# A change to a kernel

A Trainium2 kernel in raw Bass. Each change is traced through the code before it is run; then its result is given, and at the end why.

## The inputs

From the reference program:

~~~python
D_MODEL = 1024
BATCH = 1
SEQ = 512
DEPTH = 2
GRID_W = 64
CTX_LEN = 256
HEAD_DIM = 64
ROPE_BASE = 10000.0
EPS = 1e-6
NEG_INF = -1e30
ATTN_SCALE = HEAD_DIM ** -0.5
Q_BLOCK = 128
CHUNK = 128
A_GROUPS = 4
A_GROUP_DIM = 128
A_WIDTH = A_GROUPS * A_GROUP_DIM
B_HEADS = 4
B_QK_WIDTH = 2 * B_HEADS * HEAD_DIM
B_V_DIM = 2 * HEAD_DIM
B_V_WIDTH = B_HEADS * B_V_DIM
KV_START = 2 * A_WIDTH + B_QK_WIDTH
EVEN_IN = 2 * A_WIDTH + 2 * B_QK_WIDTH + B_V_WIDTH
EVEN_OUT = A_WIDTH + B_V_WIDTH
C_HEADS = 16
C_KV_HEADS = 4
C_GROUP = C_HEADS // C_KV_HEADS
WINDOW = 128
C_Q_WIDTH = C_HEADS * HEAD_DIM
C_KV_WIDTH = C_KV_HEADS * HEAD_DIM
C_IN = C_Q_WIDTH + 2 * C_KV_WIDTH
FFN_HIDDEN = ((8 * D_MODEL + 3 * 256 - 1) // (3 * 256)) * 256
N_EVEN = (DEPTH + 1) // 2
N_ODD = DEPTH // 2
N_MIXERS = 2
EXPAND = 2
D_INNER = EXPAND * D_MODEL
HG_HEAD_DIM = 128
HG_HEADS = D_INNER // HG_HEAD_DIM
HG_CHUNK = 32
N_HG_LAYERS = (DEPTH + 1) // 2
MLA_NOPE_DIM = 128
MLA_ROPE_DIM = 64
def setup_inputs(seed=0):
    out = dict(first_inputs(seed))
    for name, value in second_inputs(seed + 1).items():
        if name != "x":
            out[name + "_2"] = value
    return out
def setup_inputs(seed=0):
    import zlib
    import numpy as np
    out = dict(_drawn_inputs(seed))
    spreads = {}
    factors = {'norm1_g': 8.0,
     'norm2_g': 6.494,
     'sgu_b': 3.498,
     'diff_lq1': 200.0,
     'diff_lk1': 4.092,
     'diff_lq2': 4.177,
     'diff_subln_g': 8.0,
     'odd_sink': 8.0,
     'final_g': 2.7,
     'mla_qa_norm_2': 3.384,
     'ada_b_2': 3.043}
    for name, (base, spread) in spreads.items():
        noise = np.random.default_rng([zlib.crc32(name.encode()), seed]).standard_normal(out[name].shape)
        drawn = base * np.exp(spread * noise) if base else spread * noise
        out[name] = __import__('jax').numpy.asarray(drawn.astype(out[name].dtype))
    for name, factor in factors.items():
        out[name] = (out[name] * factor).astype(out[name].dtype)
    return out
~~~

## The kernel

This version passes the check below. Parts that the changes do not touch are left out, as marked.

~~~python
from contextlib import ExitStack
import math
import concourse.bass as bass
from concourse import mybir
F32 = mybir.dt.float32
F32R = mybir.dt.float32r
U8 = mybir.dt.uint8
BF16 = mybir.dt.bfloat16
ALU = mybir.AluOpType
ACT = mybir.ActivationFunctionType
AX_X = mybir.AxisListType.X
P = 128
# ... lines 13 to 15 left out
T = LAT + CTX
NT = T // P
# ... lines 18 to 24 left out
HEADS = 16
# ... lines 26 to 56 left out
    at, out = 0, {}
# ... lines 58 to 63 left out
SPLIT_A, _ = starts([s for s in PLAN_A if s[0] in SPLIT_STAGES])
# ... lines 65 to 71 left out
def build(nc, streamA, streamB, streamC, x_in, ctx2_in, smalls_in, consts_in, lvl_in, sgu_in, out):
    with ExitStack() as ctx:
# ... lines 74 to 76 left out
        def sem(name):
            if name not in sems:
                sems[name] = ctx.enter_context(nc.semaphore(name))
            return sems[name]
# ... lines 81 to 104 left out
        ps = ctx.enter_context(nc.psum_tensor("ps", [P, 8, 512], F32))
        psf = ps[:].rearrange("p b n -> p (b n)")
# ... lines 107 to 124 left out
        def flat(ap):
            return ap.rearrange("p a t -> p (a t)")
# ... lines 127 to 159 left out
        E.update(mix=E["vT"], pTc=E["vvT"][:, 0:2 * CTX].rearrange("p (a b) -> p a b", b=CTX), osq=sq[:, 0, :], ro=sq[:, 1, :],
                 lam=esm[:, 0:8], lstd=esm[:, 8:14], mv=esm[:, 14:26].rearrange("p (a b) -> p a b", b=2),
                 bst=esm[:, 26:62].rearrange("p (a b) -> p a b", b=6))
        E.update(q=(ringA[:, RA - 1, 0:T], E["q"]), k=(rstd[:], E["k"]))
# ... lines 164 to 175 left out
        H = dict(og=tk(HEADS // 2, T), S=tk(2, T), ql=tk(2, T), kl=tk(4, T))
        og_low_at = 16 * T
        H.update(vT=tk(T), A=rstd[:].rearrange("p (n c) -> p n c", c=P))
        HP = [dict(q=tk(T), z=tk(T), P=tk(2, T), k=tk(2, T), v=tk(NT, P)) for _ in range(2)]
        H["og_low"] = arena[:, og_low_at:og_low_at + HEADS // 2 * T].rearrange("p (a t) -> p a t", t=T)
# ... lines 181 to 184 left out
        MP = [dict(qp=tk(LAT), qph=tk(LAT), q=tk(LAT), qh=tk(LAT), z=tk(LAT), wv=tk(P)) for _ in range(2)]
# ... lines 186 to 188 left out
        M.update(tmp=rb[:, 4096:4608], oc=rb[:, 4608:5120])
# ... lines 190 to 194 left out
        M.update(qsq=pTf[:, 0:2 * LAT].rearrange("p (a b) -> p a b", b=LAT), kvsq=pTf[:, 1024:1024 + T],
                 root=st[:, 40:40 + QT + NT])
# ... lines 197 to 203 left out
                 ("norm_pre", 0, "sc", "sh", T), ("norm_post", 0, None, "gt", T),
                 ("norm_pre", 1, "sc", "sh", T), ("norm_post", 1, None, "gt", LAT)]
        MODULATED = [0, 1, 2, 3, 5, 7]
        SPLIT = [0, 1, 2, 3, 5]
        SPILL = {1: T, 2: LAT, 3: LAT, 5: LAT}
        SPILLS = list(SPILL)
        FROM_PRODUCT = {1: "even_out", 2: "ffn_out0", 3: "odd_out", 4: "ffn_out1", 6: "hg_out", 8: "mla_out"}
        SUMMED = [0, *FROM_PRODUCT]
        ADDED = {n: (DC - 2) * i for i, n in enumerate(SUMMED)}
        FREE_AT, STATS_AT = {}, {}
        free_at = stats_at = 0
        for n in range(len(NORMS)):
            if n in FROM_PRODUCT:
                FREE_AT[FROM_PRODUCT[n]] = free_at
                free_at += 4 + DC
            stats_at += 1 if n in SUMMED else DC
            STATS_AT[n] = stats_at
        X_AT = {5: 0, 7: DC, 9: 2 * DC}
        def high_slot(name, s):
            return (s + 3) % RA if name == "mla_out" else s
        def out_slot(name, k):
            return (k + 2) // 2 if OUT[name] == HC and k >= 2 else k if OUT[name] == HC else k // 2
        def out_block(name, k):
            return 0 if OUT[name] == HC and k < 2 else k % 2
        def out_ring(name, p, width):
            if name in ("hg_out", "mla_out"):
                ring = arena_r[:, 18432:18432 + 8 * T].rearrange("p (c t) -> p c t", t=T)
            else:
                ring = a_r
            return ring[:, 2 * (p % 4), 0:width], ring[:, 2 * (p % 4) + 1, 0:width]
        def out_ring_free(name, p):
            g, k = divmod(p - 4, OUT[name])
            return readA_after(name, g, out_slot(name, k))
        def out_done(name, c):
            return 6 * list(OUT).index(name) + 3 * (c // 4) + c % 4 + 1
        def product_free(name, slots, c):
            return FREE_AT[name] + slots + c + 1
        x_out = [sem("x_out_first"), sem("x_out_second")]
        inv = st[:, 32:32 + NT]
        def stat_cols(n):
            return ps[:, 5, 0:NORMS[n][4] // P]
# ... lines 245 to 250 stand in the diff
            at = (d * 5 + i) * P
            return sq[:].rearrange("p a t -> p (a t)")[:, at:at + P]
        def one_col(ap, g, j):
            return ap.rearrange("p (g j) -> p g j", j=4)[:, bass.ds(g, 1), j]
        block = ctx.enter_context(nc.Block())
        @block.sync
        def _(sp):
            groupsA = streamA.rearrange("(g s) p n -> g s p n", s=RA)
            groupsB = streamB.rearrange("(g s) p n -> g s p n", s=RB)
            groupsC = streamC.rearrange("(g s) p n -> g s p n", s=RC)
            def load_A(g, s):
                sp.wait_ge(readA, g * RA + s + 1)
                sp.dma_start(ringA[:, s, :], groupsA[bass.ds(g, 1), s].rearrange("a p n -> (a p) n")) \
                    .then_inc(landedA[s], 16)
            def load_B(g, s):
                sp.wait_ge(readB, g * RB + s + 1)
                sp.dma_start(ringB[:, s, :], groupsB[bass.ds(g, 1), s].rearrange("a p n -> (a p) n")) \
                    .then_inc(landedB[s], 16)
            def load_C(g, after=1):
                for t in range(RC):
                    if after:
                        sp.wait_ge(sem("readC"), (g - after) * RC + t + 1)
                    sp.dma_start(ringC[:, t].rearrange("p k n -> p (k n)"),
                                 groupsC[bass.ds(g, 1), t].rearrange("a p n -> (a p) n")).then_inc(landedC[t], 16)
            def load_C_aside(g):
                if g > 1:
                    sp.wait_ge(sem("readC"), (g - 1) * RC)
                for t in range(RC):
                    sp.dma_start(aside[:, t].rearrange("p k n -> p (k n)"), groupsC[g, t]).then_inc(sem("aside_in"), 16)
            def stream_A(name):
                first = START_A[name] // RA
                with sp.Fori(first, first + COUNT[name][0] * COUNT[name][1] // RA) as g:
                    for s in range(RA):
                        load_A(g, s)
            sp.dma_start(smalls[:], smalls_in).then_inc(sem("smalls_in"), 16)
            load_C(0, None)
            sp.dma_start(x[:], x_in).then_inc(sem("x_in"), 16)
            sp.dma_start(consts[:], consts_in).then_inc(sem("consts_in"), 16)
            load_C_aside(1)
            load_C(2, 2)
            load_C_aside(3)
# ... lines 292 to 336 left out
            sp.dma_start(H["og_low"], og_dram).then_inc(sem("og_back"), 16)
# ... lines 338 to 381 left out
        def _(pe):
            pe.sem_inc(readA, RA)
            pe.sem_inc(readB, RB)
            def product(ring, slot, src, bank, width, kc=DC, k0=0, start=True, stop=True, m=P, w0=0):
                for k in range(kc):
                    for t0, tn, half in pieces(width):
                        mm = nc.tensor.matmul(ps[0:m, bank + half, 0:tn], ring[:, slot, w0 + k * P:w0 + k * P + m],
# ... lines 389 to 391 left out
            def split_product(ring_r, slot, high_r, high_slot, bank, width, ks=range(DC), ready=None):
                for k in ks:
                    w = slice(k * P, (k + 1) * P)
                    if ready is not None:
                        pe.wait_ge(sem("a_ready"), ready + k + 1)
                    for i, (wk, src) in enumerate(((high_r[:, high_slot, w], x_r), (high_r[:, high_slot, w], a_r),
                                                   (ring_r[:, slot, w], x_r))):
                        for t0, tn, half in pieces(width):
                            t = slice(t0, t0 + tn)
                            mm = nc.tensor.matmul(ps[:, bank + half, 0:tn], wk, src[:, k, t], start=k == 0 and i == 0,
                                                  stop=k == DC - 1 and i == 2)
                return mm
            def split_product_A(name, g, s, bank, width, n, ks=range(DC)):
                if ks[0] == 0:
                    pe.wait_ge(sem("splitA"), splitA_after(name, g, s))
                mm = split_product(ringA_r, s, ringB_r, s, bank, width, ks, a_before(n) if s == 0 else None)
                if ks[-1] == DC - 1:
                    mm.then_inc(readA, 1)
            def split_product_B(name, g, s, bank, n, ks=range(DC)):
                if ks[0] == 0:
                    pe.wait_ge(sem("splitB"), splitB_after(name, g, s))
                mm = split_product(ringB_r, s, ringA_r, s % RH, bank, T, ks, a_before(n) if s == 0 else None)
                if ks[-1] == DC - 1:
                    mm.then_inc(readB, 1)
            def norm_stats(n):
# ... lines 417 to 438 left out
                for t in range(width // P):
                    mm = nc.tensor.transpose(rstd_ps(slice(t * P, (t + 1) * P)), inv[:, t:t + 1].broadcast_to([P, P]), ident)
# ... lines 441 to 443 left out
            def ada_rows(group, vec, bank=None, ring=ringC):
# ... lines 445 to 449 left out
                parts = [(5, 256, 0, 256), (7, 256, 256, 256)] if bank is None else [(bank, 0, 0, 512)]
# ... lines 451 to 458 left out
            def ada_fold(group, bank, col, buf=0):
                pe.wait_ge(sem("ada_copied"), group + 1)
                for c in range(4):
                    mm = nc.tensor.matmul(ps[:, bank, col + 2 * c:col + 2 * c + 2], rows[:, buf, c * P:(c + 1) * P], C("fold"),
                                          start=True, stop=True)
                mm.then_inc(sem("ada_sum"), 1)
            def out_product(name, width):
                nk, last_slot = OUT[name], COUNT[name][1] - 1
                for g in range(2):
                    def block(k, n):
# ... lines 469 to 471 left out
                        for i, (w, src) in enumerate(((w_high, high), (w_high, low), (w_low, high))):
                            for t0, tn, half in pieces(width):
                                t = slice(t0, t0 + tn)
# ... lines 475 to 526 left out
            def even():
                name = "even"
                first, second, whole = range(DC // 2), range(DC // 2, DC), range(DC)
                rows = [slice(half * HEAD, (half + 1) * HEAD) for half in range(2)]
                def group(g):
                    q, k = E["q"][g % 2], E["k"][g % 2]
                    def tile(s, bank, ks=whole):
                        split_product_B(name, g, s, bank, 0, ks)
                    def ahead(s, t0, tn, ks):
                        if t0 == 0 and ks[0] == 0:
                            pe.wait_ge(sem("splitB"), splitB_after(name, g + 1, s))
                        t = slice(t0, t0 + tn)
                        for j in ks:
                            w = slice(j * P, (j + 1) * P)
# ... lines 541 to 658 left out
            def odd():
# ... lines 660 to 665 left out
                def rotate(src, bank):
                    nc.tensor.matmul(ps[:, bank, :], C("rot128"), src, start=True, stop=True).then_inc(sem("od_rot"), 1)
                def values_to_tokens(bank):
                    for n in range(NT):
                        mm = nc.tensor.transpose(ps[:, bank, n * HEAD:(n + 1) * HEAD], O["vT"][0:HEAD, n * P:(n + 1) * P],
# ... lines 671 to 677 left out
                def piece(g, s, t0, tn, bank, ks):
                    if ks[0] == 0 and t0 == 0:
                        pe.wait_ge(sem("splitA"), splitA_after(name, g, s))
                    for k in ks:
                        w, t = slice(k * P, (k + 1) * P), slice(t0, t0 + tn)
                        for i, (wk, src) in enumerate(((ringB_r[:, s, w], x_r), (ringB_r[:, s, w], a_r), (ringA_r[:, s, w], x_r))):
                            mm = nc.tensor.matmul(ps[:, bank, 0:tn], wk, src[:, k, t], start=k == 0 and i == 0,
# ... lines 685 to 729 left out
                def scores(U):
# ... lines 731 to 737 left out
                    halves = [slice(0, HEAD), slice(HEAD, P)]
# ... lines 739 to 764 left out
                    g, hp, qt, lo, hi, w = window(U)
                    keys = list(range(lo, hi)) + [QT, QT + 1]
                    pe.wait_ge(sem("od_pt"), 2 * U + 2)
                    if U % 8 == 0:
                        pe.wait_ge(sem("od_cp"), copied(g + 1))
                    for n, key in enumerate(keys):
                        for h in range(2):
                            mm = nc.tensor.matmul(ps[h * HEAD:(h + 1) * HEAD, 5, P:2 * P], O["vtok"][g % 2][:, key, :],
                                                  O["pT"][:, h, n * P:(n + 1) * P], start=n == 0, stop=n == len(keys) - 1,
                                                  skip_group_check=True)
                    mm.then_inc(sem("od_pv"), 1)
                pe.wait_ge(sem("od_band"), 1)
                scores(0)
                for U in range(32):
                    g, u = divmod(U, 8)
                    if U < 31:
                        scores(U + 1)
                    for h in range(2):
                        turn(U, h)
                        if g < 3:
                            ahead(g + 1, u, h)
                    values(U)
                pe.wait_ge(sem("source_ready"), 3)
            def hgrn():
                def tile(h, s, bank, ks=range(DC)):
                    split_product_B("hg", h, s, bank, 5, ks)
                def values_to_tokens(h):
                    pe.wait_ge(sem("hg_vT"), h + 1)
                    for n in range(NT):
                        mm = nc.tensor.transpose(psf[:, 1024 + n * P:1024 + (n + 1) * P], H["vT"][:, n * P:(n + 1) * P], ident)
                    mm.then_inc(sem("hg_vtr"), 1)
                def pairs(h, i):
                    p = i % 2
                    pe.wait_ge(sem("hg_lvl"), h * LEVELS + i + 1)
                    if i >= 2:
                        pe.wait_ge(sem("hg_sel"), h * LEVELS + i - 1)
                    for n in range(NT):
                        for r in ((0, P),) if i == LEVELS - 1 else ((0, HEAD), (HEAD, P)):
                            at, t = 2048 + 1024 * p + n * P + r[0], slice(n * P + r[0], n * P + r[1])
                            mm = nc.tensor.matmul(psf[r[0]:r[1], at:at + r[1] - r[0]], H["kl"][:, 2 + p, t], H["ql"][:, p, t],
                                                  start=True, stop=True)
                    mm.then_inc(sem("hg_A"), 1)
# ... lines 807 to 812 stand in the diff
                    pe.wait_ge(sem("hg_ksum"), h + 1)
                    for n in range(NT):
                        mm = nc.tensor.matmul(psf[:, 2048 + n * P:2048 + (n + 1) * P], H["kl"][:, 0, n * P:(n + 1) * P],
                                              HP[e]["q"][:, n * P:(n + 1) * P], start=True, stop=True)
                    mm.then_inc(sem("hg_diag"), 1)
                    if follow:
                        tile(nxt, 1, 2, second)
                    pe.wait_ge(sem("hg_init"), h + 1)
                    pairs(h, 0)
                    pairs(h, 1)
                    if follow:
                        pe.wait_ge(sem("hg_q"), nxt + 1)
                        tile(nxt, 2, 0, first)
                    pairs(h, 2)
                    if follow:
                        tile(nxt, 2, 0, second)
                        values_to_tokens(nxt)
                    pairs(h, 3)
                    if follow:
                        pe.wait_ge(sem("hg_v"), nxt + 1)
                        tile(nxt, 3, 2, first)
                    pairs(h, 4)
                    if follow:
                        tile(nxt, 3, 2, second)
                    pairs(h, 5)
                    if follow:
                        pe.wait_ge(sem("hg_gate"), nxt * 2 + 1)
                        tile(nxt, 4, 0, first)
                    pairs(h, 6)
                    if follow:
                        tile(nxt, 4, 0, second[0:2])
                    for d in range(2):
                        if d == 1:
                            pe.wait_ge(sem("hg_sel"), (h + 1) * LEVELS)
# ... lines 847 to 853 stand in the diff
                    if follow:
# ... lines 855 to 866 stand in the diff
                                         start=n % 4 == 0, stop=False, skip_group_check=True)
                    for d in range(2):
                        for i, n in enumerate(CHUNKS[d][1:]):
                            pe.wait_ge(sem(f"hg_state{d}"), h * 5 + i + 1)
                            mm = nc.tensor.matmul(psf[:, 3072 + n * P:3072 + (n + 1) * P],
                                                  H["kl"][:, 2 * d, n * P:(n + 1) * P], state(d, i), start=False,
                                                  stop=d == 1 and n in (0, 4), skip_group_check=True)
                    mm.then_inc(sem("hg_o"), 1)
                    if follow:
                        pe.wait_ge(sem("hg_z"), nxt + 1)
                    if ahead:
                        tile(nxt + 1, 0, 0)
                    pe.wait_ge(sem("hg_on"), h + 1)
                    for n in range(NT):
                        t = slice(n * P, (n + 1) * P)
                        mm = nc.tensor.transpose(psf[:, 2048 + t.start:2048 + t.stop], H["kl"][:, 1, t], ident)
                    mm.then_inc(sem("hg_oT"), 1)
                for k in range(DC):
                    tile(0, 0, 0, [k])
                    tile(0, 1, 2, [k])
                tile(0, 2, 4)
                values_to_tokens(0)
                tile(0, 3, 6)
                pe.wait_ge(sem("hg_q"), 1)
                tile(0, 4, 0)
                pe.wait_ge(sem("hg_z"), 1)
                tile(1, 0, 0)
                with pe.Fori(0, HEADS // 2 - 1) as g:
                    for e in range(2):
                        step(g * 2 + e, e, True, True)
                step(HEADS - 2, 0, True, False)
                step(HEADS - 1, 1, False, False)
                pe.wait_ge(sem("source_ready"), 5)
            def mla():
                name = "mla_low"
                for s in range(2):
                    pe.wait_ge(landedA[s], landedA_at(name, 0, s))
                for k in range(DC):
                    pe.wait_ge(sem("a_ready"), a_before(7) + k + 1)
                    for s in range(2):
                        mm = nc.tensor.matmul(ps[:, s, :], ringA[:, s, k * P:(k + 1) * P], a[:, k, 0:LAT],
                                              start=k == 0, stop=k == DC - 1)
# ... lines 909 to 927 left out
                def queries(w_high, w_low):
                    for k in range(2):
                        w = slice(k * P, (k + 1) * P)
# ... lines 931 to 962 left out
                def scores(h, e, at):
                    B = MP[e]
# ... lines 965 to 968 left out
                    for j in range(2):
                        u = slice((at + j) * P, (at + j + 1) * P)
                        for t0, tn, half in pieces(T):
                            t = slice(t0, t0 + tn)
                            three(ps[:, 2 * j + half, 0:tn], rounded(B["qh"][:, u]), rounded(B["q"][:, u]),
                                  rounded(M["kvah"][:, t]), rounded(M["kva"][:, t]), True, False)
                    for t0, tn, half in pieces(T):
                        t = slice(t0, t0 + tn)
                        for i, (q, k) in enumerate((("qph", "kpeh"), ("qph", "kpe"), ("qp", "kpeh"))):
                            for j in range(2):
                                r, u = slice(j * HEAD, (j + 1) * HEAD), slice((at + j) * P, (at + j + 1) * P)
                                mm = nc.tensor.matmul(ps[:, 2 * j + half, 0:tn], rounded(B[q][r, u]), rounded(M[k][r, t]),
# ... lines 981 to 985 left out
                def step(h, e, follow):
# ... lines 987 to 1017 left out
                    for half in range(2):
                        pe.wait_ge(sem("ml_pl"), h * 4 + 2 * half + 2)
                        u = slice(half * CTX, (half + 1) * CTX)
# ... lines 1021 to 1095 left out
        def _(act):
            def ada_copy(group, bank=None, buf=0, folded=None):
# ... lines 1098 to 1100 left out
                if bank is None:
                    dst, src = rows[:, buf, :].rearrange("p (h n) -> p h n", h=2), ps[:, 5:8:2, 256:512]
                else:
                    dst, src = rows[:, buf, :], ps[:, bank, :]
                nc.scalar.activation(dst, src, ACT.Copy).then_inc(sem("ada_copied"), 1)
# ... lines 1106 to 1147 left out
            def norm_bias(n):
                if n in MODULATED:
                    m = MODULATED.index(n)
                    shift = MOD[NORMS[n][3], NORMS[n][1]]
                    for c in range(DC):
# ... lines 1153 to 1155 left out
                        for t0, tn, v in pieces(NORMS[n][4]):
                            t = slice(t0, t0 + tn)
# ... lines 1158 to 1175 left out
            def out_high(name, p, src):
# ... lines 1177 to 1180 left out
                nc.scalar.activation(out_ring(name, p, chunk.shape[-1])[0], chunk, ACT.Copy).then_inc(sem("out_high"), 1)
            def even():
                def group(g):
                    follow = g < 3
                    def evacuate(s, bank, dst, fn):
                        act.wait_ge(readB, readB_after("even", g, s))
                        to = E[dst][0] if s < 2 else E[dst]
                        nc.scalar.activation(to, psf[:, bank * 512:bank * 512 + T], fn).then_inc(sem("ev_" + dst.rstrip("T")), 1)
                    def ahead(s, t0, tn):
# ... lines 1190 to 1194 left out
                        nc.scalar.activation(E[dst][1 - g % 2][:, t0:t0 + tn], ps[:, 3, 0:tn], ACT.Copy).then_inc(sem("ev_" + dst), 1)
# ... lines 1196 to 1206 left out
                    def copy_p(u):
# ... lines 1208 to 1212 left out
                        nc.scalar.activation(dst, src.rearrange("p (n t) -> p n t", t=P), ACT.Copy).then_inc(sem("ev_pt"), 1)
                    if g == 0:
                        ada_copy(4, 4, 0, 4)
                        evacuate(0, 0, "q", ACT.Copy)
                        evacuate(1, 2, "k", ACT.Copy)
                    evacuate(2, 4, "vvT", ACT.Copy)
# ... lines 1219 to 1225 left out
                    nc.scalar.activation(E["vvtok"].rearrange("p a b -> p (a b)"), psf[:, 3072:3072 + T], ACT.Copy) \
# ... lines 1227 to 1259 left out
            def odd():
                def evacuate(g, i):
# ... lines 1262 to 1278 left out
                    nc.scalar.activation(dst, src, ACT.Copy).then_inc(sem("od_cp"), 1)
# ... lines 1280 to 1289 left out
                def copy_p(U, h):
# ... lines 1291 to 1294 left out
                    nc.scalar.activation(O["pT"][:, h, 0:n], psf[:, 2048:2048 + n], ACT.Copy).then_inc(sem("od_pt"), 1)
# ... lines 1296 to 1298 left out
                for U in range(32):
# ... lines 1300 to 1310 left out
                    nc.scalar.activation(O["o"][:, 2 * g + hp, qt * P:(qt + 1) * P], ps[:, 5, P:2 * P], ACT.Copy) \
# ... lines 1312 to 1335 left out
            def copy_out(name, width, n, src, ready):
# ... lines 1337 to 1341 left out
                def copy(c):
                    out_finished(name, c)
                    nc.scalar.activation(a[:, c, 0:width], psf[:, 1024 * (c % 4):1024 * (c % 4) + width], ACT.Copy) \
# ... lines 1345 to 1355 left out
                for c in range(4, DC):
                    out_finished(name, c)
                    square(n, c, psf[:, 1024 * (c % 4):1024 * (c % 4) + width])
                    copy(c)
            def hgrn():
                def evacuate(h, s, bank, dst, fn, done, **more):
                    act.wait_ge(readB, readB_after("hg", h, s))
                    return nc.scalar.activation(dst, psf[:, bank * 512:bank * 512 + T], fn, **more).then_inc(sem(done), 1)
                low, oml = (lbs[:, i, :].rearrange("p (d g e) -> p d g e", d=2, e=2) for i in (2, 3))
                def gate(h, e, d, bank):
                    act.wait_ge(readB, readB_after("hg", h, 2 + d))
                    src = psf[:, bank * 512:bank * 512 + T]
                    nc.scalar.activation(HP[e]["P"][:, 1 - d, :], src, ACT.Sigmoid)
                    nc.scalar.activation(HP[e]["k"][:, 1 - d, :], src, ACT.Sigmoid, scale=-1.0).then_inc(sem("hg_gate"), 1)
                def bounded(g, e, d):
                    P_, k_ = HP[e]["P"][:, 1 - d, :], HP[e]["k"][:, 1 - d, :]
                    act.drain()
                    nc.scalar.activation(P_, P_, ACT.Identity, bias=low[:, d, bass.ds(g, 1), e], scale=oml[:, d, bass.ds(g, 1), e])
                    nc.scalar.activation(k_, k_, ACT.Copy, scale=oml[:, d, bass.ds(g, 1), e]).then_inc(sem("hg_k"), 1)
                def values(h, e):
                    act.wait_ge(sem("hg_vtr"), h + 1)
                    nc.scalar.activation(HP[e]["v"].rearrange("p a b -> p (a b)"), psf[:, 1024:1024 + T], ACT.Copy) \
                        .then_inc(sem("hg_v"), 1)
                def high(h, s):
                    act.wait_ge(landedB[s], landedB_at("hg", h))
                    act.wait_ge(readB, readB_after("hg", h, (-2, -1, -3, 0, 1)[s]))
                    nc.scalar.activation(ringA_r[:, s % RH, :], ringB[:, s, :], ACT.Copy).then_inc(sem("hg_high"), 1)
                def step(g, e, follow, ahead):
                    h, G = g * 2 + e, g + e
                    nxt, B = h + 1, HP[1 - e]
                    if follow:
                        evacuate(nxt, 0, 0, B["q"], ACT.Silu, "hg_q")
                        high(nxt, 3)
                        evacuate(nxt, 1, 2, H["vT"], ACT.Copy, "hg_vT")
                        high(nxt, 4)
                        gate(nxt, 1 - e, 0, 0)
                        values(nxt, 1 - e)
                        bounded(G, 1 - e, 0)
                        gate(nxt, 1 - e, 1, 2)
                        if ahead:
                            high(nxt + 1, 0)
# ... lines 1397 to 1403 stand in the diff
                        if ahead:
                            high(nxt + 1, 1)
                            high(nxt + 1, 2)
                    act.wait_ge(sem("hg_o"), h + 1)
                    nc.scalar.activation(H["kl"][:, 0, :], psf[:, 3072:3072 + T], ACT.Square).then_inc(sem("hg_osq"), 1)
                    act.wait_ge(sem("hg_inv"), h + 1)
                    nc.scalar.activation(inv[:, 0:NT], inv[:, 0:NT], ACT.Sqrt)
                    act.drain()
                    for n in range(NT):
                        last = nc.scalar.activation(H["kl"][:, 1, n * P:(n + 1) * P], psf[:, 3072 + n * P:3072 + (n + 1) * P],
                                                    ACT.Copy, scale=inv[:, n:n + 1])
                    last.then_inc(sem("hg_on"), 1)
                evacuate(0, 0, 0, HP[0]["q"], ACT.Silu, "hg_q")
                high(0, 3)
                evacuate(0, 1, 2, H["vT"], ACT.Copy, "hg_vT")
                high(0, 4)
                gate(0, 0, 0, 4)
                values(0, 0)
                gate(0, 0, 1, 6)
                high(1, 0)
                for d in range(2):
                    bounded(0, 0, d)
                evacuate(0, 4, 0, HP[0]["z"], ACT.Silu, "hg_z")
                high(1, 1)
                high(1, 2)
                with act.Fori(0, HEADS // 2 - 1) as g:
                    for e in range(2):
                        step(g, e, True, True)
                step(HEADS // 2 - 1, 0, True, False)
                step(HEADS // 2 - 1, 1, False, False)
            def mla():
                act.wait_ge(readA, readA_after("mla_low", 0, 3))
                nc.scalar.activation(M["qa"].rearrange("p a b -> p (a b)"), psf[:, 0:1024], ACT.Copy)
                nc.scalar.activation(M["qsq"].rearrange("p a b -> p (a b)"), psf[:, 0:1024], ACT.Square)
                nc.scalar.activation(M["kva"], psf[:, 1024:1024 + T], ACT.Copy)
                nc.scalar.activation(M["kvsq"], psf[:, 1024:1024 + T], ACT.Square)
                nc.scalar.activation(M["kpe"], psf[:, 2048:2048 + T], ACT.Copy).then_inc(sem("ml_set_act"), 1)
                act.wait_ge(sem("ml_set_dve"), 1)
                nc.scalar.activation(M["root"], M["root"], ACT.Sqrt).then_inc(sem("ml_set_act"), 1)
                act.wait_ge(sem("ml_set_dve"), 2)
                for name in ("qa", "kva", "kpe"):
                    nc.scalar.activation(rounded(M[name + "h"]), M[name], ACT.Copy).then_inc(sem("ml_set_act"), 1)
                act.wait_ge(sem("ml_set_pe"), 3)
                nc.scalar.activation(rounded(M["kvTh"].rearrange("p a b -> p (a b)")), psf[:, 2048:2048 + T], ACT.Copy) \
                    .then_inc(sem("ml_set_act"), 1)
                def weights(h, e):
                    W = ringA[:, 2 * e, :]
                    act.wait_ge(sem("ml_wc_done"), h + 1)
                    nc.scalar.activation(ML["wch"], ps[:, 6, 0:2 * P], ACT.Copy)
                    nc.scalar.activation(MP[e]["wv"], W[:, 512:640], ACT.Copy)
                    nc.scalar.activation(ML["wph"], W[:, 640:640 + 2 * P], ACT.Copy).then_inc(sem("ml_wc"), 1)
                def positional(h, e):
                    act.wait_ge(readA, mla_read(h, 0))
                    nc.scalar.activation(MP[e]["qp"], ps[:, 6, :], ACT.Copy).then_inc(sem("ml_qp"), 1)
                def latent_queries(h, e):
                    act.wait_ge(sem("ml_q_done"), h + 1)
                    nc.scalar.activation(rounded(MP[e]["qh"]), ps[:, 6, :], ACT.Copy).then_inc(sem("ml_q"), 1)
                def rotated(h, e):
                    act.wait_ge(sem("ml_rope"), h + 1)
                    nc.scalar.activation(rounded(MP[e]["qph"]), MP[e]["qp"], ACT.Copy).then_inc(sem("ml_qph"), 1)
# ... lines 1464 to 1473 left out
                def step(h, e, follow):
                    n = h + 1
                    def copy_p(u):
                        act.wait_ge(sem("ml_tr"), h * 4 + u + 1)
                        nc.scalar.activation(rounded(M["pT"][:, :, u * P:(u + 1) * P]),
                                             psf[:, 2048:2048 + T].rearrange("p (n t) -> p n t", t=P), ACT.Copy) \
# ... lines 1480 to 1496 left out
                    nc.scalar.activation(M["oc"], ps[:, 6, :], ACT.Copy).then_inc(sem("ml_oc"), 1)
# ... lines 1498 to 1526 left out
            for n in range(NT):
                nc.scalar.activation(lvl[:, :, n * P:(n + 1) * P], lvl_f, ACT.Copy) \
# ... lines 1529 to 1544 left out
            for s in range(3):
                act.wait_ge(landedB[s], landedB_at("hg", 0))
                nc.scalar.activation(ringA_r[:, s, :], ringB[:, s, :], ACT.Copy).then_inc(sem("hg_high"), 1)
            norm(5)
            hgrn()
            copy_out("hg_out", T, 6, lambda k: H["og_low"][:, k, :] if k < DC else H["og"][:, k - DC, :], 5)
# ... lines 1551 to 1556 left out
        def _(dve):
            TT, TS, STT = nc.vector.tensor_tensor, nc.vector.tensor_scalar, nc.vector.scalar_tensor_tensor
            def norm(n):
# ... lines 1560 to 1563 left out
                TS(inv[:, 0:nt], stat_cols(n), 1.0 / D, EPS, ALU.mult, ALU.add)
                dve.drain()
                nc.vector.reciprocal(inv[:, 0:nt], inv[:, 0:nt]).then_inc(sem("inv_ready"), 1)
                if n == 0:
                    dve.wait_ge(sem("ada_sum"), 4)
                    m, b = ada_places(0, 4, 4)
                    ada_mod(flat(m), flat(b), 2, 0)
                    dve.drain()
                if scale:
                    m = MOD[scale, l]
                    STT(coef[:], mod[:, m:m + DC, :], 1.0, gain, ALU.add, ALU.mult)
# ... lines 1575 to 1579 left out
                def low(c):
                    dve.wait_ge(sem("a_high"), DC * SPLIT.index(n) + c + 1)
                    for t0, tn, v in pieces(width):
                        t, at = slice(t0, t0 + tn), MOD[shift, l] + c
                        last = STT(a_r[:, c, t], a[:, c, t], mod[:, at, v:v + 1], x_r[:, c, t].bitcast(F32), ALU.add, ALU.subtract)
                    last.then_inc(sem("a_ready"), 1)
                def add_back(c):
                    dve.drain()
                    TT(x[:, c, 0:width], x[:, c, 0:width], a[:, c, 0:width], ALU.add).then_inc(sem("x_ready"), 1)
                for c in range(DC):
                    for t0, tn, v in pieces(width):
                        t = slice(t0, t0 + tn)
# ... lines 1592 to 1609 left out
            def ada_mod(dst, bias, bank, col):
                TT(dst, ps[:, bank, col:col + dst.shape[1]], bias, ALU.add)
# ... lines 1612 to 1624 left out
            def residual(name, gate, width, back, n, src):
# ... lines 1626 to 1628 left out
                def add_to_x(c):
# ... lines 1630 to 1635 left out
                    for t0, tn, v in pieces(width):
                        xs, at = x[:, c, t0:t0 + tn], 1024 * (c % 4) + t0
                        last = STT(xs, psf[:, at:at + tn], mod[:, gate + c, v:v + 1], xs, ALU.mult, ALU.add)
# ... lines 1639 to 1658 left out
            def add_square(n, c):
# ... lines 1660 to 1662 left out
                TT(rstd[:, 0:width], rstd[:, 0:width], sq[:, c % 2, 0:width], ALU.add).then_inc(sem("sq_added"), 1)
            def ffn_in(l, width):
                name = f"ffn_in{l}"
                m, b = ada_places(12 * (l + 1), 11, 4)
                with dve.Fori(0, COUNT[name][0]) as g:
                    for j in range(2):
# ... lines 1669 to 1672 left out
                        if j == 1:
                            dve.wait_ge(sem("ada_sum"), g + 12 * (l + 1) + 1)
                            ada_mod(flat(m[:, bass.ds(g, 1), :]), flat(b[:, bass.ds(g, 1), :]), 7, 256)
# ... lines 1676 to 1681 left out
            def even():
# ... lines 1683 to 1686 left out
                def group(g):
# ... lines 1688 to 1697 left out
                    def difference(u):
                        c, t = 4 * (u % 2), slice(0 if u < QT else LAT, T)
# ... lines 1700 to 1706 left out
                        if u < QT:
                            STT(p0[:, 0:LAT], p1[:, CTX:T], st[:, 25 + c:26 + c], p0[:, 0:LAT], ALU.mult, ALU.add)
                        STT(p0[:, LAT:T], p1[:, 0:CTX], st[:, 25 + c:26 + c], p0[:, LAT:T], ALU.mult, ALU.add).then_inc(sem("ev_p"), 1)
                    def rope_in(i, dst, bank):
                        n = 2 * g + i + (3 if bank == 3 else 1)
                        dve.wait_ge(sem("ev_rot"), n)
                        rope(dst[:, 0:LAT], ps[:, bank, :], E["tmp"][:, i, :], cos, sin)
                        dve.drain()
                        TT(dst[:, 0:LAT], dst[:, 0:LAT], E["tmp"][:, i, :], ALU.add).then_inc(sem("ev_rope"), 1)
# ... lines 1716 to 1733 left out
                    TS(E["lstd"], E["mv"][:, :, 1], EPS, None, ALU.add)
# ... lines 1735 to 1745 left out
                    TT(E["mix"].rearrange("p (n c) -> p n c", c=P), vps, bias, ALU.add).then_inc(sem("ev_cat"), 1)
# ... lines 1747 to 1751 left out
                    gated = TT(flat(cat_a[:, bass.ds(g, 1), :]), E["mix"], E["u"], ALU.mult)
# ... lines 1753 to 1757 left out
                    ada_mod(flat(mod_p[:, bass.ds(g, 1), :]), flat(bias_p[:, bass.ds(g, 1), :]), 2, 0)
# ... lines 1759 to 1765 left out
                    TS(E["ro"], psf[:, at:at + T], 1.0 / P, EPS, ALU.mult, ALU.add).then_inc(sem("ev_ms_out"), 1)
# ... lines 1767 to 1771 left out
                    STT(flat(cat_b[:, bass.ds(g, 1), :]), psf[:, 3072:3072 + T], lam[:, 6:7], E["ro"],
# ... lines 1773 to 1777 left out
            def odd():
# ... lines 1779 to 1781 left out
                def rope_in(g, i):
# ... lines 1783 to 1788 left out
                    TT(dst, dst, tmp, ALU.add).then_inc(sem("od_rope"), 1)
# ... lines 1790 to 1800 left out
                def normalise(U):
                    n = window(U)[5] + CTX
                    for h in range(2):
                        dve.wait_ge(sem("od_exp"), 2 * U + h + 1)
                        TT(st[:, 22 + h:23 + h], st[:, 16 + h:17 + h], st[:, 18 + h:19 + h], ALU.add)
# ... lines 1806 to 1824 left out
            def hgrn():
                og_g = H["og"].rearrange("p (g e) t -> p g e t", e=2)
# ... lines 1827 to 1833 left out
                def level(hd, e, i):
                    B, h, p = HP[e], 1 << i, i % 2
                    keys, P_, S_ = H["kl"][:, 2 + p, :], B["P"], H["S"]
                    P_queries, S_keys = both_ways(P_, 0, T + h, h), both_ways(S_, h, T - h, h)
                    if i >= 2:
                        dve.wait_ge(sem("hg_A"), hd * LEVELS + i - 1)
                    for d in range(2):
                        k_ = half(B["k"][:, 1 - d, :], h, d)
                        if i > 0:
                            TT(half(keys, h, d), k_, half(S_[:, 1 - d, :], h, d), ALU.mult)
                        else:
                            nc.vector.tensor_copy(half(keys, h, d), k_)
                    TT(halves(H["ql"][:, p, :], h), halves(B["q"], h), P_queries, ALU.mult).then_inc(sem("hg_lvl"), 1)
                    dve.drain()
                    if i == 0:
                        nc.vector.tensor_copy(S_keys, P_queries)
                        nc.vector.memset(both_ways(S_, 0, T + h, h), 1.0)
                    else:
                        TT(S_keys, S_keys, both_ways(P_, 0, T + 2 * h - 1, h, True), ALU.mult)
                    dve.drain()
                    if i > 0:
                        dve.wait_ge(sem("hg_A"), hd * LEVELS + i)
                    TT(P_queries, P_queries, both_ways(P_, h, T - 1, h, True), ALU.mult)
                    dve.drain()
                def select(i):
                    at = 2048 + 1024 * (i % 2)
                    nc.vector.copy_predicated(flat(H["A"]), lvl[:, i, :], psf[:, at:at + T]).then_inc(sem("hg_sel"), 1)
                def prepare(g, e):
                    hd, B = g * 2 + e, HP[e]
                    dve.wait_ge(sem("hg_k"), hd * 2 + 2)
                    TT(H["kl"][:, 0, :], B["k"][:, 0, :], B["k"][:, 1, :], ALU.add).then_inc(sem("hg_ksum"), 1)
                def begin(g, e):
                    dve.wait_ge(sem("hg_q"), g * 2 + e + 1)
                    level(g * 2 + e, e, 0)
                def step(g, e, store, follow, ahead=True):
                    hd, B = g * 2 + e, HP[e]
                    nxt = hd + 1
                    dve.wait_ge(sem("hg_diag"), hd + 1)
                    TT(H["A"], psf[:, 2048:2048 + T].rearrange("p (n c) -> p n c", c=P),
                       ident.unsqueeze(1).broadcast_to([P, NT, P]), ALU.mult).then_inc(sem("hg_init"), 1)
                    for i in range(1, LEVELS):
                        level(hd, e, i)
                        select(i - 1)
                        if follow and i in (1, 3):
                            low(nxt, 3 + i // 2)
# ... lines 1879 to 1889 stand in the diff
                    for i in range(5):
                        for d in range(2):
# ... lines 1892 to 1898 stand in the diff
                            else:
                                dve.wait_ge(sem(f"hg_state{d}"), hd * 5 + i)
                                STT(state(d, i), state(d, i - 1), B["P"][:, 1 - d, at:at + 1], add, ALU.mult, ALU.add) \
                                    .then_inc(sem(f"hg_state{d}"), 1)
                    if follow and ahead:
                        low(nxt + 1, 1)
                        low(nxt + 1, 2)
                    dve.wait_ge(sem("hg_osq"), hd + 1)
                    nc.vector.reduce_sum(inv[:, 0:NT], H["kl"][:, 0, :].rearrange("p (n c) -> p n c", c=P), AX_X)
                    dve.drain()
                    TS(inv[:, 0:NT], inv[:, 0:NT], 1.0 / P, EPS, ALU.mult, ALU.add)
                    dve.drain()
                    nc.vector.reciprocal(inv[:, 0:NT], inv[:, 0:NT]).then_inc(sem("hg_inv"), 1)
                    if follow:
                        prepare(*follow)
                        begin(*follow)
                    if store:
                        dve.wait_ge(sem("og_out"), 16 * (hd + 1))
                    dve.wait_ge(sem("hg_oT"), hd + 1)
                    STT(og_stage if store else one(og_g, g - G8, e), psf[:, 2048:2048 + T], SM("o_norm"), B["z"],
                        ALU.mult, ALU.mult).then_inc(sem("hg_free"), 1)
                dve.wait_ge(sem("lvl_ready"), NT)
                dve.sem_inc(sem("hg_free"), 1)
                dve.sem_inc(sem("og_out"), 16)
                low(0, 3)
                low(0, 4)
                prepare(0, 0)
                low(1, 0)
                begin(0, 0)
                low(1, 1)
                low(1, 2)
                for lo, hi, store in ((0, G8, True), (G8, HEADS // 2 - 1, False)):
                    with dve.Fori(lo, hi) as g:
                        step(g, 0, store, (g, 1))
                        step(g, 1, store, (g + 1, 0))
                g = HEADS // 2 - 1
                step(g, 0, False, (g, 1), False)
                step(g, 1, False, None)
                dve.drain()
                dve.sem_inc(sem("source_ready"), 1)
            def mla():
                cos, sin = C("cos64"), C("sin64")
                dve.wait_ge(sem("ml_set_pe"), 1)
                TS(M["root"][:, 0:QT], ps[:, 0, 0:QT], 1.0 / (2 * P), EPS, ALU.mult, ALU.add)
                TS(M["root"][:, QT:], ps[:, 0, QT:QT + NT], 1.0 / P, EPS, ALU.mult, ALU.add)
# ... lines 1944 to 1947 left out
                TT(M["kpe"][:, 0:LAT], M["kpe"][:, 0:LAT], M["tmp"], ALU.add)
# ... lines 1949 to 1971 left out
                def rope_q(h, e):
# ... lines 1973 to 1976 left out
                    TT(q, q, M["tmp"], ALU.add).then_inc(sem("ml_rope"), 1)
# ... lines 1978 to 1986 left out
                def step(g, e, follow):
# ... lines 1988 to 1995 left out
                    def low(u):
                        at = slice(u * P, (u + 1) * P)
# ... lines 1998 to 2048 left out
            TS(lbs[:, 3, :], lbs[:, 2, :], -1.0, 1.0, ALU.mult, ALU.add)
# ... lines 2050 to 2082 left out
            out_lows("hg_out", 6, lambda k: H["og_low"][:, k, :] if k < DC else H["og"][:, k - DC, :])
# ... lines 2084 to 2188 left out
        for at in (0, HEAD):
# ... lines 2190 to 2236 left out
~~~

## The check

Each version is built for the chip and then run in the instruction-level simulator with its race detector on. The run must end, and the outputs must be finite and agree with the reference within bounds. A version can fail by a data race, a semaphore race, a deadlock, NaN or inf, wrong values, a read of memory that it has not written, or a refusal by the build. The simulator fills memory that was never written with NaN and refuses most reads of bytes that still belong to an earlier tile. The race detector takes semaphore waits and drains, with what follows from them, as order. Queue order serves between TensorE's matmuls and transposes, except in the row-tile case below; on another engine it does not order a compute instruction's write after an earlier compute instruction's read, whatever the distance. It also counts as data races, when nothing orders them, two engines on one PSUM bank and 32-partition quadrant, reads included; two matmuls from different row tiles of one tiling mode into one bank and quadrant; and two Pool instructions in which different Q7 cores both read or both write the same 16 partitions, the cores being counted from each operand's start partition. A wait on an engine's compute instruction covers its earlier compute instructions. Most reads of SBUF or PSUM bytes last written under another tensor's name are refused, padding included.

## Change 1, to the kernel above

~~~diff
--- before.py
+++ after.py
@@ -245,6 +245,9 @@
         def rstd_ps(t):
             return psf[:, 6 * 512 + t.start:6 * 512 + t.stop]
         CHUNKS = [[4, 5, 0, 1, 2, 3], [5, 4, 3, 2, 1, 0]]
+        def added(d, n):
+            at = 2048 + n * P if d else {4: 2816, 5: 2944, 0: 3840, 1: 3968, 2: 2048}[n]
+            return psf[:, at:at + P]
         def ktok(d):
             return H["ql"][:, d, :].rearrange("p (b c) -> p b c", c=P)
         def state(d, i):
@@ -807,6 +810,7 @@
                 def step(h, e, follow, ahead):
                     nxt = h + 1
                     first, second = range(DC // 2), range(DC // 2, DC)
+                    pe.wait_ge(sem("hg_gate"), h * 2 + 2)
                     if follow:
                         tile(nxt, 1, 2, first)
                     pe.wait_ge(sem("hg_free"), h + 1)
@@ -847,7 +851,7 @@
                             if follow:
                                 tile(nxt, 4, 0, second[2:3])
                         pe.wait_ge(sem("hg_kS"), h * 2 + d + 1)
-                        for n in range(NT):
+                        for n in CHUNKS[d][:-1]:
                             at = 3072 - 1024 * d + n * P
                             mm = nc.tensor.transpose(psf[:, at:at + P], H["kl"][:, 2 * d + 1, n * P:(n + 1) * P], ident)
                         mm.then_inc(sem("hg_ktr"), 1)
@@ -855,12 +859,8 @@
                         tile(nxt, 4, 0, second[3:4])
                     for d in range(2):
                         pe.wait_ge(sem("hg_kt"), h * 2 + d + 1)
-                        if d == 0 and follow:
-                            pe.wait_ge(sem("hg_gate"), nxt * 2 + 2)
-                        bank = 2 + 2 * d
-                        for n in range(NT):
-                            mm = nc.tensor.matmul(psf[:, bank * 512 + n * P:bank * 512 + (n + 1) * P], ktok(d)[:, n, :],
-                                                  HP[e]["v"][:, n, :], start=True, stop=True)
+                        for n in CHUNKS[d][:-1]:
+                            mm = nc.tensor.matmul(added(d, n), ktok(d)[:, n, :], HP[e]["v"][:, n, :], start=True, stop=True)
                         mm.then_inc(sem("hg_add"), 1)
                     for n in range(NT):
                         nc.tensor.matmul(psf[:, 3072 + n * P:3072 + (n + 1) * P], H["A"][:, n, :], HP[e]["v"][:, n, :],
@@ -1397,7 +1397,7 @@
                         bounded(G, 1 - e, 1)
                     for d in range(2):
                         act.wait_ge(sem("hg_ktr"), h * 2 + d + 1)
-                        nc.scalar.activation(flat(ktok(d)), psf[:, 3072 - 1024 * d:3072 - 1024 * d + T], ACT.Copy) \
+                        nc.scalar.activation(flat(ktok(d))[:, d * P:], psf[:, 3072 - 1024 * d + d * P:3072 - 1024 * d + T], ACT.Copy) \
                             .then_inc(sem("hg_kt"), 1)
                     if follow:
                         evacuate(nxt, 4, 0, B["z"], ACT.Silu, "hg_z")
@@ -1879,11 +1879,13 @@
                     dve.drain()
                     dve.wait_ge(sem("hg_A"), (hd + 1) * LEVELS)
                     for d in range(2):
-                        TT(H["kl"][:, 2 * d + 1, :], B["k"][:, 1 - d, :], H["S"][:, 1 - d, :], ALU.mult).then_inc(sem("hg_kS"), 1)
+                        t = slice(d * P, T)
+                        TT(H["kl"][:, 2 * d + 1, t], B["k"][:, 1 - d, t], H["S"][:, 1 - d, t], ALU.mult).then_inc(sem("hg_kS"), 1)
                         if d == 0:
                             select(LEVELS - 1)
                     for d in range(2):
-                        TT(H["kl"][:, 2 * d, :], B["q"], B["P"][:, 1 - d, :], ALU.mult)
+                        t = slice(0, T - d * P)
+                        TT(H["kl"][:, 2 * d, t], B["q"][:, t], B["P"][:, 1 - d, t], ALU.mult)
                     if follow and ahead:
                         low(nxt + 1, 0)
                     dve.drain()
@@ -1892,7 +1894,7 @@
                             n = CHUNKS[d][i]
                             if i == 0:
                                 dve.wait_ge(sem("hg_add"), hd * 2 + d + 1)
-                            add = psf[:, (2 + 2 * d) * 512 + n * P:(2 + 2 * d) * 512 + (n + 1) * P]
+                            add = added(d, n)
                             at = n * P + (P - 1 if d == 0 else 0)
                             if i == 0:
                                 nc.vector.tensor_copy(state(d, i), add).then_inc(sem(f"hg_state{d}"), 1)
~~~

### Trace

Step 1. The diff in order.
- Hunk 1 adds `added(d, n)`: d=1 gives columns 2048 + 128n; d=0 gives 4→2816, 5→2944, 0→3840, 1→3968, 2→2048.
- Hunk 2 puts `pe.wait_ge(sem("hg_gate"), h * 2 + 2)` at the head of the PE's `step`.
- Hunk 3 transposes only `CHUNKS[d][:-1]`: 4,5,0,1,2 for d=0 and 5,4,3,2,1 for d=1.
- Hunk 4 drops the `nxt * 2 + 2` gate wait and sends the add products to `added(d, n)` in place of banks 2-3 (d=0) and 4-5 (d=1).
- Hunk 5 makes the ACT copy to `ktok(1)` begin at column 128.
- Hunk 6 narrows `kl[:, 3]` to columns 128..767 and `kl[:, 2]` to 0..639.
- Hunk 7 makes the DVE read `added(d, n)`.

Step 2. Geometry. CTX is 256 and LAT is 512, so T=768 and NT=6. A bank is 512 fp32 columns of `psf`: bank 4 is 2048..2559, bank 5 is 2560..3071, bank 6 is 3072..3583, bank 7 is 3584..4095. The d=0 products therefore lie in bank 5 (2816, 2944), bank 7 (3840, 3968) and bank 4 (2048). The d=1 products are 5→2688, 4→2560 (bank 5), 3→2432, 2→2304, 1→2176 (bank 4). No two of the ten blocks overlap in columns, since d=1 never uses n=0. They do share banks.

Step 3. Hunk 2: can the new gate wait hang? At h=0 it asks for 2. ACT's `gate(0, 0, 0, 4)` and `gate(0, 0, 1, 6)` give 2 before the loop, from tiles the PE issued before `step`. At h=7 it asks for 16. `gate(7, .., 1, 2)` is in ACT's step 6, fed by `tile(7, 3, 2)` in the PE's step 6, and ACT meets it before its `hg_ktr` waits there. At h=15 it asks for 32, given in step 14. No cycle. Its purpose is also met: `tile(nxt, 1, 2, first)` overwrites bank 2 only after the gate's read of it.

Step 4. Hunks 3, 5 and 6: is a skipped chunk used? For d=0 chunk n=3 is not transposed, yet ACT still copies 3072..3839, columns 3456..3583 included. At h=0 those hold `tile(0, 3, 6)`, and later the preceding head's output, so they were written. The product loop skips n=3, so that copy is dead. For d=1 chunk 0 is skipped by the transposes, by the copy (from 2176) and by the products. `kl[:, 2]` loses columns 640..767, chunk 5, but its readers are `CHUNKS[1][1:]` = 4,3,2,1,0. `kl[:, 3]` loses chunk 0, which nothing transposes. On the DVE, i runs 0..4, exactly the five products per direction. The values are complete.

Step 5. Does the d=0 product meet ACT's read of the transposed d=1 keys? Trace h=0.
- The PE's d=1 transposes write 2176..2815 (banks 4 and 5) and make `hg_ktr` 2.
- ACT's d=0 copy reads 3072..3839 and makes `hg_kt` 1. ACT's d=1 copy waits for `hg_ktr` 2 and reads `psf[:, 2176:2816]`, banks 4 and 5; on completion `hg_kt` is 2.
- The PE's d=0 product loop has `pe.wait_ge(sem("hg_kt"), h * 2 + d + 1)`, which is 1. That covers only the first copy.
- The first product, n=4, writes 2816..2943, in bank 5; n=5 writes 2944..3071, also bank 5; n=2 writes 2048..2175, in bank 4.

Nothing between makes the PE wait for `hg_kt` 2. With `follow` there is only `tile(nxt, 4, 0, second[3:4])`, which has no wait at that point: `split_product_B` waits only when `ks[0]` is 0, and `ready` is given only for s=0. In the other direction, ACT's d=1 copy waits on `hg_ktr` alone, which precedes the products. So a PE write and an ACT read use bank 5 on all 128 partitions with no order. The columns differ (2816 against an end of 2816, exclusive), but the Trainium skill's PSUM page says a collision goes by bank and quadrant, disjoint columns included. The old d=0 products went to banks 2 and 3, where this copy did not read; the move exposes it.

Step 6. Is it the same at a middle head and the last? At h=7 the wait is 15 and the second copy gives 16. At h=15 it is 31 against 32, without the tile in between. The pair is open at every head.

Step 7. Does the DVE's read meet the d=1 products? At i=0, d=0 it waits for `hg_add` hd*2+1, then `tensor_copy(state(0, 0), add)` reads 2816..2943 in bank 5. The PE goes on, after `hg_kt` h*2+2, to write 2688 and 2560, in bank 5. Nothing makes the PE wait for `hg_state0` before them; its first such wait comes after the A·v products. A second unordered pair.

Step 8. Bank 7. The PE's A·v products for n=4 and 5 write 3584..3839. The DVE reads 3840 at i=2 and 3968 at i=3 for d=0. The A·v products follow `hg_add` directly and wait for no state, so these reads are unordered with them too. `start=n % 4 == 0` at n=4 clears only bits of bank 7, not data, so the finished products at 3840 keep their values; the fault there is order.

Step 9. Other places. d=0 products at 3840 and 3968 against ACT's d=0 copy, which reads bank 7 up to 3839: closed by the wait for `hg_kt` h*2+1. Transposes for d=1 in banks 4-5 against the last `copy_predicated`s: `pe.wait_ge(sem("hg_sel"), (h + 1) * LEVELS)` closes it. The new slices are legal fp32 accesses, each product is 128 columns inside one bank, and the DVE takes one PSUM operand in each `STT`.

Step 10. Weighing. The build has nothing to refuse, no wait hangs and the values would be right. The pairs of steps 5, 7 and 8 are unordered by semaphores at every head, the one in step 5 being met first, at h=0. The forecast is a data race: a PSUM bank conflict in bank 5 between the PE's d=0 add products and ACT's copy of the d=1 keys.

Verdict before the run: it fails with a data race (chance of passing: 4 in 100).

### Result

The version failed with a data race.

~~~text
PsumBankConflict: PSUM bank conflict (core 0): Activation READ(ps) and the earlier PE WRITE(ps) both use PSUM bank 4, partitions 0-31, and nothing orders them: the earlier instruction is PE instruction #9360 and engine Activation is only synchronized with PE instructions through #9349.
Prior Instruction I-8419 :  PE Matmult out=[dt.float32@ps_set+2048:[[4096, 128], [1, 128]]] in=[dt.float32@arena_set+17920:[[24832, 128], [1, 128]], dt.float32@arena_set+7936:[[24832, 128], [1, 128]]] start_tensor_calc=True stop_tensor_calc=True tile_size=(128, 128) tile_position=(0, 0)  update:S[hg_add]++1
Current Instruction I-13115 : ACT Activation wait:S[hg_ktr]>=R[Activation_tmp_13112] out=[dt.float32@arena_set+8576:[[24832, 128], [1, 640]]] in=[dt.float32@ps_set+2176:[[4096, 128], [1, 640]], 0, 1, 0] func=ActivationFunctionType.Copy  update:S[hg_kt]++1
~~~

## Trying a fix

Step 5 found this pair; the message shows its bank 4 side: `hg_add` matmul at 2048 (n=2), then ACT's 640-column read from 2176, ordered only through PE #9349, not #9360. The PE needs the second `hg_kt`; steps 7 and 8 need the second `hg_add` and fourth `hg_state0`.

~~~diff
--- before.py
+++ after.py
@@ -859,9 +859,11 @@
                         tile(nxt, 4, 0, second[3:4])
                     for d in range(2):
-                        pe.wait_ge(sem("hg_kt"), h * 2 + d + 1)
+                        pe.wait_ge(sem("hg_kt"), h * 2 + 2)
                         for n in CHUNKS[d][:-1]:
                             mm = nc.tensor.matmul(added(d, n), ktok(d)[:, n, :], HP[e]["v"][:, n, :], start=True, stop=True)
                         mm.then_inc(sem("hg_add"), 1)
                     for n in range(NT):
+                        if n == 4:
+                            pe.wait_ge(sem("hg_state0"), h * 5 + 4)
                         nc.tensor.matmul(psf[:, 3072 + n * P:3072 + (n + 1) * P], H["A"][:, n, :], HP[e]["v"][:, n, :],
                                          start=n % 4 == 0, stop=False, skip_group_check=True)
@@ -1894,5 +1896,5 @@
                             n = CHUNKS[d][i]
                             if i == 0:
-                                dve.wait_ge(sem("hg_add"), hd * 2 + d + 1)
+                                dve.wait_ge(sem("hg_add"), hd * 2 + 2)
                             add = added(d, n)
                             at = n * P + (P - 1 if d == 0 else 0)
~~~

Both ACT copies now precede every add product, all ten products precede the DVE's first state read, and the read of 3968 (i=3, fourth `hg_state0`) precedes the first A·v write to bank 7. The new risk is a deadlock, but ACT's copies need only `hg_ktr`, and the four states need only `hg_add` and earlier states, so no cycle forms. A hidden conflict through a left-out line remains possible; a pass is likely. Chance of passing: 88 in 100.

The patched version passed the check.

The run confirms the three edits together; no run tested one alone, and the patched version was not run on a chip. By the code each closes a pair of its own, so the patch cures the race. It keeps `added` and the early gate wait, but gives up overlaps, among them d=0 products with ACT's second copy, d=1 products with the DVE's first state copy, and A·v for n=4 and 5 with four d=0 states.

## Why change 1 failed

The deciding rule is the stated check's: two engines on one PSUM bank and 32-partition quadrant need an order, disjoint columns included. The PSUM page agrees.

Before the change the d=0 products went to banks 2 and 3, which neither ACT's d=1 copy nor the d=1 products used, and the A·v products had banks 6 and 7 without a state read in them.

A chip would be harmed when the accesses overlap in time (not run): the PSUM page gives `PSUM_COLLISION`, status 1004 and mostly wrong data for the reader.

The trace in hindsight. Step 5 decided it: it found only `hg_kt` 1 between ACT's d=1 copy and the d=0 products, and listed the n=2 product in bank 4.

Step 10 is false in "a PSUM bank conflict in bank 5": the pair reported is in bank 4. By the code the bank 5 products at 2816 and 2944 are equally unordered, but the message does not name them. The recounts of steps 2, 3, 6 and 9 hold. Step 4 is incomplete on columns 3456 to 3583: before ACT's d=0 copy, `pairs` for i = 1, 3 and 5 has overwritten their two diagonal 64-column blocks, so only the rest holds the older data. Its conclusions, that the columns were written and that the copy is dead, stand.

Steps 7 and 8 named further unordered pairs, in banks 5 and 7. No message shows either; by the code both are real, and the patched version orders them with the waits for `hg_add` at `hd * 2 + 2` and `hg_state0` at `h * 5 + 4`. The steps that decided the result rest on printed lines. Step 2 takes `CTX` and `LAT` from left-out lines, and the message's 640-column read, T less 128, agrees with T=768.

To carry over. When matmul outputs move to other PSUM columns, list every other engine's read or write of the same bank and 32-partition quadrant, and check that each is ordered before or after the matmul. A wait that puts such accesses before the matmul must cover the last of them, not just the first of two copies.
